# A change to a kernel

A Trainium2 kernel in raw Bass. Each change is traced through the code before it is run; then its result is given, and at the end why.

## The inputs

From the reference program:

~~~python
D_MODEL = 2048
BATCH = 1
SEQ = 512
DEPTH = 1
DEC_BATCH = 8
DEC_SEQ = 8
PAST_LEN = 4096
PAGE_SIZE = 128
D_MIX = D_MODEL
HEAD_DIM = 128
A_WIDTH = D_MIX // 2
A_HEADS = A_WIDTH // HEAD_DIM
B_WIDTH = D_MIX - A_WIDTH
B_GROUPS = B_WIDTH // HEAD_DIM
CHUNK = 128
CONV_W = 3
D_FF = ((8 * D_MODEL) // 3 + 255) // 256 * 256
IN_COLS = 2 * A_WIDTH + 3 * B_WIDTH
EPS = 1e-6
kernel_name = "hybrid_chunk_sgu_shortconv_convffn_step"
_drawn_inputs = setup_inputs
def setup_inputs(seed: int = 0) -> dict:
    key = jax.random.key(seed)
    ks = jax.random.split(key, 24)
    f32 = jnp.float32
    nrm = lambda k, s, sc=1.0: (jax.random.normal(k, s, f32) * sc)
    gain = lambda k, s: 1.0 + 0.1 * jax.random.normal(k, s, f32)
    return {
        "x_prompt": nrm(ks[0], (BATCH, SEQ, D_MODEL)),
        "x_sample": nrm(ks[1], (DEC_BATCH, DEC_SEQ, D_MODEL)),
        "state_conv_mix": nrm(ks[2], (DEPTH, DEC_BATCH, CONV_W - 1, B_WIDTH)),
        "state_conv_ffn": nrm(ks[3], (DEPTH, DEC_BATCH, CONV_W - 1, D_FF)),
        "norm_mix_g": gain(ks[4], (DEPTH, D_MODEL)),
        "w_in": nrm(ks[5], (DEPTH, D_MODEL, IN_COLS), D_MODEL ** -0.5),
        "sgu_norm_g": gain(ks[6], (DEPTH, A_WIDTH)),
        "w_s": nrm(ks[7], (DEPTH, A_HEADS, CHUNK, CHUNK), CHUNK ** -0.5),
        "b_s": gain(ks[8], (DEPTH, A_HEADS, CHUNK)),
        "conv_mix_w": nrm(ks[9], (DEPTH, CONV_W, B_WIDTH), CONV_W ** -0.5),
        "conv_mix_b": nrm(ks[10], (DEPTH, B_WIDTH), 0.01),
        "out_norm_a_g": gain(ks[11], (DEPTH, A_WIDTH)),
        "out_norm_b_g": gain(ks[12], (DEPTH, B_WIDTH)),
        "w_out": nrm(ks[13], (DEPTH, D_MIX, D_MODEL), D_MIX ** -0.5),
        "norm_ffn_g": gain(ks[14], (DEPTH, D_MODEL)),
        "w_gate": nrm(ks[15], (DEPTH, D_MODEL, D_FF), D_MODEL ** -0.5),
        "w_up": nrm(ks[16], (DEPTH, D_MODEL, D_FF), D_MODEL ** -0.5),
        "conv_ffn_w": nrm(ks[17], (DEPTH, CONV_W, D_FF), CONV_W ** -0.5),
        "conv_ffn_b": nrm(ks[18], (DEPTH, D_FF), 0.01),
        "w_down": nrm(ks[19], (DEPTH, D_FF, D_MODEL), D_FF ** -0.5),
        "final_norm_g": gain(ks[20], (D_MODEL,)),
    }
def setup_inputs(seed=0):
    import zlib
    import numpy as np
    out = dict(_drawn_inputs(seed))
    spreads = {}
    factors = {'conv_mix_b': 8.0, 'conv_ffn_b': 8.0}
    for name, (base, spread) in spreads.items():
        noise = np.random.default_rng([zlib.crc32(name.encode()), seed]).standard_normal(out[name].shape)
        drawn = base * np.exp(spread * noise) if base else spread * noise
        out[name] = __import__('jax').numpy.asarray(drawn.astype(out[name].dtype))
    for name, factor in factors.items():
        out[name] = (out[name] * factor).astype(out[name].dtype)
    return out
~~~

## The kernel

This version passes the check below. Parts that the changes do not touch are left out, as marked.

~~~python
from contextlib import ExitStack
import concourse.bass as bass
from concourse import mybir
F32 = mybir.dt.float32
F32R = mybir.dt.float32r
ALU = mybir.AluOpType
ACT = mybir.ActivationFunctionType
ds = bass.ds
P = 128
def build_layer(nc, x_prompt, x_sample, state_conv_mix, state_conv_ffn, norm_mix_g, w_in, sgu_norm_g,
                w_s, b_s, conv_mix_w, conv_mix_b, out_norm_a_g, out_norm_b_g, w_out, norm_ffn_g,
                w_gate, w_up, conv_ffn_w, conv_ffn_b, w_down, final_norm_g,
# ... lines 13 to 18 left out
    assert w_s.shape[2] == P and AW % P == 0 and conv_mix_b.shape[1] == AW and DM == 2 * AW
    SAMP = NB * NS
    T = SEQ + SAMP
    HALF = T // 2
# ... lines 23 to 25 left out
    FT = FF // P
    PK = KT // 2
    PJ = KT // 2
    STD = 4
    PAIRS = FT // 2
# ... lines 31 to 46 left out
    with ctx:
        def psum(name, shape):
            return ctx.enter_context(nc.psum_tensor(name, shape, F32))
        def sem(name):
            return ctx.enter_context(nc.semaphore(name))
# ... lines 52 to 55 left out
        def sb(name, shape, dt=F32, at=None):
            n = 4
            for s in shape[1:]:
                n *= s
            n = -(-n // 32) * 32
            off = place[0] if at is None else at
            if at is None:
                place[0] += n
                assert place[0] <= base + ARENA, (name, place[0] - base)
            return nc.alloc_sbuf_tensor_at(name, shape, dt, offset=off)
# ... lines 66 to 68 left out
        h_at = place[0]
# ... lines 70 to 91 left out
        FORM = 2 * PJ * HALF * 4
        assert place[0] <= n_at + 2 * FORM and h_at + 4 * FORM == n_at
        place[0] = n_at + 2 * FORM
# ... lines 95 to 109 left out
        stage = sb("stage", [P, 2, 2, HALF], F32R, at=rms_at)
# ... lines 111 to 116 left out
        assert 3 * HALF <= (4 + 2 * NB) * FT
        ffn_stage = sb("ffn_stage", [P, 7, P], at=zpad_at)
        mix_stage = sb("mix_stage", [P, 2, P], at=zpad_at + 3584)
        facc = sb("facc", [P, T], at=zpad_at)
        ident = sb("ident", [P, P])
        ones_r = sb("ones_r", [P, P], F32R)
        ones = ones_r[:, :].bitcast(F32)
        mix_rows = sb("mix_rows", [P, ROWS, HEADS])
        vecs = sb("vecs", [P, 104])
        small = sb("small", [P, 32])
        ffn_rows = sb("ffn_rows", [P, ROWS, FT], at=place[0])
        rows_end = place[0] + ROWS * FT * 4
        scaled = sb("scaled", [P, T])
        vec_nat = sb("vec_nat", [P, P], at=vn_at)
        mixst_nat = sb("mixst_nat", [P, P], at=vn_at + P * 4)
        mixst = sb("mixst", [P, 2 * NB, HEADS])
        sel = sb("sel", [P, NB, NS])
        assert max(rows_end, place[0]) <= base + ARENA
        hq = sb("hq", [P, 4, 2, PJ, HALF], F32R, at=h_at)
        tq = sb("tq", [P, 2, 2, PJ, HALF], F32R, at=n_at)
# ... lines 137 to 143 stand in the diff
        down1 = sb("down1", [P, JM, 2, 2, P], at=w_hi_at + 8192)
        down_v1 = sb("down_v1", [P, 3, 2, 2, P], at=h_at + 2 * FORM + 8192)
        dw_hi = sb("dw_hi", [P, 4, JM, P], F32R, at=w_hi_at)
# ... lines 147 to 153 stand in the diff
        ssq_nat = small[:, 0:TB + 1]
        rms_nat = small[:, 8:8 + TB + 1]
        eps_t = small[:, 16:17]
        blk_mask = small[0:SAMP, 24:24 + NB]
        xg_bufs = [scaled, u_gelu, rms, rb]
        fin_g = [rms, rb]
        fin_sq = [u_gelu, vn]
        G_MIX, G_FFN, G_FIN, G_SGU, G_OUT, MIX_W, MIX_B = 0, 16, 32, 48, 56, 72, 96
        ps = psum("ps", [P, 8, 512])
        def pair(p, half):
            return ps[:, 2 * p + half, 0:HALF]
        def xq(js, e, half):
            return X[:, :, :].rearrange("p (j e) (h t) -> p j e h t", e=2, h=2)[:, js, e, half, :]
        def xqr(js, e, half):
            return Xr[:, :, :].rearrange("p (j e) (h t) -> p j e h t", e=2, h=2)[:, js, e, half, :]
        T_BANK, SSQ_BANK, MIX_BANK = 4, 5, 6
        t_samp = ps[0:SAMP, 7, 0:128]
# ... lines 171 to 174 left out
        lo_ready = sem("lo_ready")
# ... lines 176 to 203 left out
        act_stored = sem("act_stored")
# ... lines 205 to 237 left out
        vn_ready = sem("vn_ready")
        v_t = sem("v_t")
        v_ready = sem("v_ready")
        v_out = [sem(f"v_out{i}") for i in range(2)]
        mix_done = sem("mix_done")
        mix_read = sem("mix_read")
        y_raw = sem("y_raw")
        y_sq = sem("y_sq")
        y_ready = sem("y_ready")
        yhi_ready = sem("yhi_ready")
        ylo_ready = sem("ylo_ready")
        z_ready = sem("z_ready")
        pads_ready = sem("pads_ready")
        rows_saved = sem("rows_saved")
        tap2_done = sem("tap2_done")
        tap1_done = sem("tap1_done")
        conv_done = sem("conv_done")
# ... lines 255 to 260 stand in the diff
        rows_staged = sem("rows_staged")
        rows_out = sem("rows_out")
        fsq_ready = sem("fsq_ready")
        fg_ready = sem("fg_ready")
        facc_done = sem("facc_done")
        f_t = sem("f_t")
        f_ready = sem("f_ready")
        fssq_done = sem("fssq_done")
        frms_ready = sem("frms_ready")
        frrms_ready = sem("frrms_ready")
        out_d = sem("out_d")
        out_a = sem("out_a")
        stored = sem("stored")
        stored_sp = sem("stored_sp")
        scratch = nc.dram_tensor("xT_scratch", [P, KT * T], F32).ap()
        xp, xs = x_prompt[0], x_sample.rearrange("b s d -> (b s) d")
        zs = zpad[:, 2 + SEQ:ZP].rearrange("p (b t) -> p b t", b=NB)
        def samp8(ap):
            return ap.rearrange("p (b t) -> p b t", b=NB)
        def conv_samp(buf):
            return buf[:, SEQ:SEQ + NB * (NS + 2)].rearrange("p (b t) -> p b t", b=NB)[:, :, 2:NS + 2]
        assert CV == SEQ + NB * (NS + 2)
        def xg_of(kq, n):
            return xg_bufs[kq][:, 0:4 * n].rearrange("p (k t) -> p k t", k=4)
        x2_scratch = nc.dram_tensor("x2_scratch", [P, KT * T], F32).ap()
        act_scratch = nc.dram_tensor("act_scratch", [P, NQ * PAIRS * T], F32).ap()
        act_forms = act_scratch.rearrange("p (t j s) -> p t j s", t=NQ, j=PAIRS)
        def visit(v):
            f0, n = CHUNKS[v // VISITS]
            return f0, n, v % VISITS
        def down_buf(v):
            return down_v1 if v == 1 else (down0, down1)[v % 2]
        def down_sum(v):
            n = visit(v)[1]
            return down_s0[:, 0:n] if v == 0 else down_s[:, v % 2, 0:n]
        def down_form(v, k):
# ... lines 297 to 302 stand in the diff
        def first_piece(i, u):
            return i * (4 * NQ) + (N0 - 4 * NQ + NQ * u)
        def banks(v):
            if v < LAST_V:
                b = 4 * (v % 2)
                return b, b + 1, b + 2, b + 3
            a, c, d = ((0, 2, 3), (2, 3, 0), (3, 0, 2))[(v - LAST_V) % 3]
            return a, 1, c, d
        block = ctx.enter_context(nc.Block())
        @block.sync
        def _(sp):
            def load(q, c, src, first=False):
                if not first:
                    sp.wait_ge(lo_ready, q - 1)
                dst = raw[:, c % 2]
                if len(src.shape) == 3 and src.shape[2] != P:
                    dst = dst.rearrange("p (k j) c -> p k (j c)", k=4)
                sp.dma_start(dst, src).then_inc(raw_landed[c % 2], 16)
# ... lines 321 to 324 left out
            def tile2(w, n, q, first=False):
                for half in range(2):
                    load(q + half, half, col(w, n, half), first=first)
            sp.dma_start(vec_nat[0:KT, :], norm_mix_g[0].rearrange("(t c) -> t c", c=P)).then_inc(gain_landed, 16)
            for tb in range(TB + 1):
                if tb < TB:
                    sp.dma_start(x_nat[tb][:, :], xp[tb * P:(tb + 1) * P, :]).then_inc(xnat_landed[tb], 16)
                else:
                    sp.dma_start(x_nat[tb][0:SAMP, :], xs).then_inc(xnat_landed[tb], 16)
                if tb == 2:
                    tile2(w_in, HEADS, 0, first=True)
            tile2(w_in, HEADS + 1, 2)
            with sp.Fori(1, HEADS // 2) as i:
                for s in range(2):
                    tile2(w_in, i * 2 + (HEADS + s), i * 4 + 2 * s)
            with sp.Fori(0, HEADS // 2) as i:
                for s in range(2):
                    tile2(w_in, i * 2 + s, i * 4 + (2 * HEADS + 2 * s))
            with sp.Fori(0, HEADS) as i:
                for s, part in enumerate((4, 3, 2)):
                    tile2(w_in, i + part * HEADS, i * 6 + (4 * HEADS + 2 * s))
            with sp.Fori(0, KT) as i:
# ... lines 347 to 353 left out
            def quad_loads(i, u, first=False):
                n, f = first_piece(i, u), i * 4 + u
                if first:
                    sp.wait_ge(lo_ready, n - 1)
                else:
                    sp.wait_ge(lo_ready, n - 2)
                sp.dma_start(raw[:, 0], wpart(w_gate, f, 0)).then_inc(raw_landed[0], 16)
                if first:
                    sp.wait_ge(lo_ready, n)
                sp.dma_start(raw[:, 1], wpart(w_gate, f, 1)).then_inc(raw_landed[1], 16)
                if first:
                    sp.wait_ge(b12_read, 1)
                else:
                    sp.wait_ge(lo_ready, n - 1)
                sp.dma_start(raw_c[:, :, :], wpart(w_up, f, 0)).then_inc(c_landed, 16)
                if not first:
                    sp.wait_ge(lo_ready, n)
                sp.dma_start(raw_d[:, :, :], wpart(w_up, f, 1)).then_inc(d_landed, 16)
            for u in range(4):
                quad_loads(1, u, first=u == 0)
            with sp.Fori(2, FT // 4) as i:
                for u in range(4):
                    quad_loads(i, u)
            for v in range(VISITS * len(CHUNKS)):
                f0, n, g = visit(v)
                sp.wait_ge(lo_ready, N_LAST + 5 if v < 2 else D0 + NQ * (v - 1))
                sp.dma_start(down_buf(v)[:, 0:n].rearrange("p j e n c -> p (j e) (n c)"),
                             w_down[0][2 * f0 * P:2 * (f0 + n) * P, g * 2 * P:(g + 1) * 2 * P].rearrange(
                                 "(k p) c -> p k c", p=P)).then_inc(down_landed[v % 2], 16)
            for n, tb in enumerate((1, 3)):
                sp.wait_ge(out_a, n + 1)
                sp.dma_start(y_prompt[0][tb * P:(tb + 1) * P, :], out_nat[:, tb, :]).then_inc(stored_sp, 16)
            sp.wait_ge(rows_out, 5 * 16)
            sp.wait_ge(v_out[0], 16 * HEADS // 2)
            sp.wait_ge(v_out[1], 16 * HEADS // 2)
            sp.wait_ge(stored_sp, 2 * 16)
            sp.wait_ge(stored, 3 * 16)
        @block.gpsimd
        def _(pool):
            g = nc.gpsimd
            g.memset(ident[:, :], 0.0).then_inc(consts_ready, 1)
            g.memset(mix_rows[:, :, :].rearrange("p r t -> p (r t)"), 1.0).then_inc(consts_ready, 1)
            g.memset(small[:, :], EPS).then_inc(consts_ready, 1)
            pool.wait_ge(consts_ready, 3)
            g.affine_select(out=ident[:, :], in_=ident[:, :], compare_op=ALU.not_equal, fill=1.0, base=0,
# ... lines 399 to 472 left out
                save_rows(i, mix_rows, i)
            for s in range(4):
                pool.wait_ge(ylo_ready, 4 * s + 4)
                g.dma_start(X[:, 4 * s:4 * s + 4, :].rearrange("p k t -> p (k t)"),
                            scratch[:, 4 * s * T:(4 * s + 4) * T]).then_inc(resid_in, 16)
            pool.wait_ge(ssq_done, KT + 2)
            g.memset(acc[:, :], 0.0).then_inc(acc_done, 1)
            pool.wait_ge(acc_done, 2 * HEADS + 2)
            def spill(m, out):
                g.dma_start(x2_scratch[:, ds(m * T, T)],
                            X[:, ds(m, 1), :].rearrange("p a t -> p (a t)")).then_inc(out, 16)
            with pool.Fori(0, 12) as m:
                square_sum(m, (tile_read, m + (IN_TILES + 1)), m * 2 + (2 * HEADS + 2), x2_out[0])
            for m in range(12, KT - 1):
                square_sum(m, (tile_read, m + (IN_TILES + 1)), m * 2 + (2 * HEADS + 2), x2_out[1])
            pool.wait_ge(tile_read, IN_TILES + KT)
            spill(KT - 1, x2_out[1])
# ... lines 490 to 498 stand in the diff
                save_rows(f + HEADS, ffn_rows, f)
            pads_ffn(0)
            rows_ffn(0)
            pads_ffn(1)
            store_act(0, 0)
            rows_ffn(1)
            pads_ffn(2)
            store_act(0, 1)
            rows_ffn(2)
            pads_ffn(3)
            store_act(0, 2)
            store_act(0, 3)
            store_act(1, 0)
            rows_ffn(3)
            pads_ffn(4)
            store_act(1, 1)
            def quad_after_odd(q, j, first=False):
                if not first:
# ... lines 517 to 525 left out
            quad_after_odd(4, 1, first=True)
# ... lines 527 to 534 left out
            quad_after_odd(FT - 4, PAIRS - 3)
            quad_after_even(FT - 3, PAIRS - 2)
            quad_after_odd(FT - 2, PAIRS - 2)
            store_act(PAIRS - 1, 0)
            def load_form(k, *free):
                f0, n = CHUNKS[k // NQ]
                pool.wait_ge(*free)
                g.dma_start(slots[k % 12][:, 0:n].bitcast(F32).rearrange("p j s t -> p (j s t)"),
                            act_forms[:, k % NQ, f0:f0 + n, :].rearrange("p j s -> p (j s)")
                            ).then_inc(form_landed[k % 12], 16)
            def load_x(n):
                g.dma_start(X[:, 4 * n:4 * n + 4, :].rearrange("p k t -> p (k t)"),
                            x2_scratch[:, 4 * n * T:(4 * n + 4) * T]).then_inc(x_back[n], 16)
            def sums13(v):
                pool.wait_ge(down_landed[v % 2], 16 * (v // 2 + 1))
                if v == 1:
                    pool.wait_ge(piece_done, D0)
                g.tensor_tensor(down_sum(v), down_form(v, 6), down_form(v, 5), ALU.add).then_inc(s13_ready, 1)
                g.tensor_tensor(down_form(v, 6), down_form(v, 0), down_form(v, 6), ALU.subtract).then_inc(s13_ready, 1)
            def snap_add(v, n, ready, j, half):
                pool.wait_ge(ready, v + 1)
                xt = X[:, j, half * HALF:(half + 1) * HALF]
                g.tensor_tensor(xt, xt, snaps[:, n, :], ALU.add).then_inc(snap_added, 1)
            def fin_sum(j):
# ... lines 559 to 565 stand in the diff
            rows_ffn(FT - 1)
            pool.wait_ge(piece_done, D0)
            load_x(0)
            store_act(PAIRS - 1, 1)
            load_x(1)
            for v in range(VISITS * len(CHUNKS)):
                ch, gv = v // VISITS, v % VISITS
                if v == 1:
                    pool.wait_ge(rows_staged, 1)
                    g.dma_start(new_ffn_prompt[0, 0].rearrange("r (t c) -> (r t) c", c=P), ffn_stage[0:2 * FT, 0, :]).then_inc(rows_out, 16)
                    rows = new_ffn_sample[0].rearrange("b k (t c) -> (b k t) c", c=P)
                    g.dma_start(rows[0:5 * P, :].rearrange("(n p) c -> p n c", p=P), ffn_stage[:, 1:6, :]).then_inc(rows_out, 16)
                    g.dma_start(rows[5 * P:2 * NB * FT, :], ffn_stage[0:2 * NB * FT - 5 * P, 6, :]).then_inc(rows_out, 16)
                    g.dma_start(new_mix_prompt[0, 0].rearrange("r (t c) -> (r t) c", c=P), mix_stage[0:16, 0, :]).then_inc(rows_out, 16)
                    g.dma_start(new_mix_sample[0].rearrange("b k (t c) -> (b k t) c", c=P), mix_stage[:, 1, :]).then_inc(rows_out, 16)
                if v == 2:
                    pool.wait_ge(rows_out, 5 * 16)
                    g.memset(facc[:, :], 0.0).then_inc(facc_done, 1)
# ... lines 584 to 591 left out
                snap_add(v, 1, p5_snap, 2 * gv + 1, 1)
                if v + 1 < VISITS * len(CHUNKS):
                    sums13(v + 1)
                if v > LAST_V:
                    fin_sum(2 * gv - 1)
                snap_add(v, 2, u2_snap, 2 * gv, 1)
                if v in (0, 1):
                    load_x(v + 2)
                if v == 1:
                    store_act(PAIRS - 1, 2)
                    for k in (7, 8):
                        load_form(k, piece_done, N_LAST + 5)
                if v == 2:
                    for k in (9, 10):
                        load_form(k, lo_ready, D0 + 2 * NQ)
                    load_form(11, piece_done, N_LAST + 4)
                if v == 3:
# ... lines 609 to 615 stand in the diff
                    for t in (5, 6):
                        load_form(NQ * (ch + 1) + t, piece_done, D0 + NQ * v + t - 4)
            fin_sum(KT - 2)
            fin_sum(KT - 1)
            for n, tb in enumerate((0, 2, 4)):
                pool.wait_ge(out_d, n + 1)
                if tb < TB:
                    g.dma_start(y_prompt[0][tb * P:(tb + 1) * P, :], out_nat[:, tb, :]).then_inc(stored, 16)
                else:
                    g.dma_start(y_sample.rearrange("b s d -> (b s) d"), out_nat[0:SAMP, tb, :]).then_inc(stored, 16)
        @block.scalar
        def _(act):
            a = nc.scalar
            def split_hi(q, c, free=None):
                if free is not None:
                    act.wait_ge(*free)
                act.wait_ge(raw_landed[c % 2], landed(q, c))
                a.activation(w_hi[:, c % 4], raw[:, c % 2], ACT.Copy).then_inc(hi_ready, 1)
            def down_hi(m):
# ... lines 635 to 638 left out
                elif k == 1:
                    act.wait_ge(s13_ready, 2 * v + 1)
                elif k in (3, 4):
                    act.wait_ge(s24_ready, 2 * v + k - 2)
                elif k == 6:
                    act.wait_ge(s13_ready, 2 * v + 2)
                a.activation(dw_hi[:, m % 4, 0:visit(v)[1]], down_form(v, k), ACT.Copy).then_inc(hi_ready, 1)
            def landed(q, c):
                return (q - c % 2) * 8 + 16
            def root(n, scale, prev):
                act.wait_ge(ssq_done, n)
                if prev is not None:
                    act.wait_ge(*prev)
# ... lines 652 to 654 left out
            a.activation(vecs[:, 0:KT], ps[:, 1, 0:KT], ACT.Copy).then_inc(vec_ready, 1)
            def x_hi(u):
# ... lines 657 to 659 left out
                a.activation(h_hi[:, 4 * kq:4 * kq + 4, tb * P:tb * P + n], xg_of(kq, n),
                             ACT.Copy).then_inc(xhi_ready, 1)
# ... lines 662 to 667 left out
            for tb in range(TB + 1):
                n = P if tb < TB else SAMP
                for kq in range(4):
                    u = 4 * tb + kq
                    x_hi(u)
                    a.activation(X[:, 4 * kq:4 * kq + 4, tb * P:tb * P + n],
                                 ps[:, 4 + kq, 0:4 * n].rearrange("p (k t) -> p k t", k=4),
                                 ACT.Copy).then_inc(xT_copied, 1)
# ... lines 676 to 678 left out
                elif tb == 2:
# ... lines 680 to 682 left out
                    a.activation(vecs[:, KT:], ps[:, 2, KT:104], ACT.Copy).then_inc(vec_ready, 1)
                    a.activation(mixst[:, :, :].rearrange("p r t -> p (r t)"), ps[:, 2, 128:256],
                                 ACT.Copy).then_inc(vec_ready, 1)
                elif tb == 3:
# ... lines 687 to 694 left out
            a.activation(rb[:, 0:SEQ], ps[:, SSQ_BANK, :], ACT.Copy)
            a.activation(rb[:, SEQ:T], ssq_samp, ACT.Copy).then_inc(rms_ready, 1)
# ... lines 697 to 712 left out
            for n in range(2):
                a.activation(wsT[:, 4 * n:4 * n + 4, :].rearrange("p h i -> p (h i)"), ps[:, 4 + n, :],
                             ACT.Copy).then_inc(param_ready, 1)
            a.activation(ffnv[:, 0:11, :].rearrange("p r t -> p (r t)"), ps[:, 6, 0:11 * FT],
                         ACT.Copy).then_inc(param_ready, 1)
            a.activation(ffnv[:, 11:, :].rearrange("p r t -> p (r t)"), ps[:, 7, 0:9 * FT],
                         ACT.Copy).then_inc(param_ready, 1)
# ... lines 720 to 727 left out
            def v_store(i, s):
                act.wait_ge(v_t, i + 1)
                a.activation(v_nat[:, s, 0:TB, :].rearrange("p b d -> p (b d)"), ps[:, T_BANK, :], ACT.Copy)
                a.activation(v_nat[0:SAMP, s, TB, :], t_samp, ACT.Copy).then_inc(v_ready, 1)
# ... lines 732 to 750 left out
            def tap2(k, w, b, prev):
                act.wait_ge(z_ready, k + 1)
                act.wait_ge(pads_ready, k + 1)
                if prev is not None:
                    act.wait_ge(*prev)
                a.activation(cv[:, :], zpad[:, 2:ZP], ACT.Identity, bias=b, scale=w).then_inc(tap2_done, 1)
            def group_b(i, c, first=False, last=False):
# ... lines 758 to 760 left out
                tap2(i, vecs[:, ds(i + (MIX_W + 16), 1)], vecs[:, ds(i + MIX_B, 1)],
                     None if first else (y_raw, i + HEADS))
                split2_hi(q + 6, c + 2, q + 3)
                if last:
# ... lines 765 to 767 left out
            group_b(0, 0, first=True)
# ... lines 769 to 773 left out
            group_b(HEADS - 1, 2, last=True)
            def y_hi(k):
                act.wait_ge(y_ready, k + 1)
                a.activation(h_hi[:, ds(k, 1), :].rearrange("p a t -> p (a t)"),
                             X[:, ds(k, 1), :].rearrange("p a t -> p (a t)"), ACT.Copy).then_inc(yhi_ready, 1)
# ... lines 779 to 792 left out
            a.activation(sq[:, :], X[:, KT - 1, :], ACT.Square).then_inc(xsq_ready, 1)
            split_hi(G0 + 3, 3, (piece_done, G0))
            root(3 + KT, 1.0 / DM, (y_ready, KT))
            for half in range(2):
                for j in range(PJ):
                    act.wait_ge(xn_ready, half * KT + 2 * j + 2)
                    a.activation(hq[:, 2 * half:2 * half + 2, 0, j, :], X[:, 2 * j:2 * j + 2, half * HALF:(half + 1) * HALF],
                                 ACT.Copy).then_inc(hqhi_ready, 1)
            def tap2_ffn(f):
                tap2(f + HEADS, ffnv[:, 2, ds(f, 1)], ffnv[:, 3, ds(f, 1)], (act_prod, f))
            def silu(f):
                act.wait_ge(conv_done, f + (HEADS + 1))
                a.activation(cv[:, :], cv[:, :], ACT.Silu).then_inc(silu_done, 1)
            def act_hi(j, r, first=False):
                if r == 0:
                    act.wait_ge(act_sub, j * 4 + 1)
                elif r == 1:
# ... lines 810 to 818 stand in the diff
                return i * 64 + (u * 16 + 16 - 64)
            def sums(i, u, k):
                return i * 16 + (u * 4 + k - 16)
            def form_hi(i, u, t):
                n = first_piece(i, u) + t
                c = (N0 + NQ * u + t) % 4
                act.wait_ge(piece_done, n - 3)
                if t == 0:
                    act.wait_ge(raw_landed[0], a_landed(i, u))
                    form = raw[:, 0]
                elif t == 1:
                    act.wait_ge(raw_landed[1], a_landed(i, u))
                    form = raw[:, 1]
                elif t == 2:
                    act.wait_ge(sum_done, sums(i, u, 1))
                    form = raw_e
                elif t == 3:
                    act.wait_ge(sum_done, sums(i, u, 3))
                    form = raw[:, 0]
                elif t == 4:
                    act.wait_ge(sum_done, sums(i, u, 4))
                    form = raw[:, 1]
                elif t == 5:
# ... lines 842 to 846 left out
                a.activation(w_hi[:, c], form if t in (0, 1, 3, 4) else form[:, :, :], ACT.Copy).then_inc(hi_ready, 1)
            def t_form_hi(dst, x, subs):
                for h in range(2):
                    js = slice(4 * h, 4 * h + 4)
                    act.wait_ge(t_sub, subs - 1 + h)
                    a.activation(dst(js), x(js), ACT.Copy).then_inc(t_hi, 1)
            def std_quad(q):
# ... lines 854 to 863 left out
                a.activation(zpad[:, 2:2 + HALF], ps[:, b, 0:HALF], ACT.Copy)
                a.activation(zpad[:, 2 + HALF:2 + SEQ], ps[:, b + 1, 0:SEQ - HALF], ACT.Copy)
                a.activation(zs[:, :, 2:], samp8(ps[:, b + 1, SEQ - HALF:HALF]), ACT.Copy).then_inc(z_ready, 1)
# ... lines 867 to 869 left out
                elif q == STD - 1:
# ... lines 871 to 876 left out
                elif q == 2:
                    act_hi(0, 2)
                    act.wait_ge(t_lo, 4)
                    t_form_hi(lambda js: xqr(js, 0, 0), lambda js: xq(js, 0, 1), 8)
                    act_hi(0, 3)
                if q < STD - 1:
                    split2_hi(n + 6, 2, n + 3)
                    act_hi(q // 2, q % 2, first=q == 0)
                else:
                    act_hi(q // 2, q % 2)
# ... lines 887 to 889 left out
                elif q == 2:
# ... lines 891 to 894 left out
            def quad(i, u, prev=True, last=False):
                q = i * 4 + u
                j = i * 2 + (-1, 0, 0, 1)[u]
                n = first_piece(i, u)
                b = 4 * (u % 2)
                form_hi(i, u, 3)
                if prev:
                    silu(q - 1)
                    s4(q - 1, n, 4 - b)
                act.wait_ge(piece_done, n + 1)
                act.wait_ge(z_ready, q + HEADS)
                a.activation(snap[:, :], ps[:, b, 0:HALF], ACT.Copy).then_inc(s1_done, 1)
                form_hi(i, u, 4)
                if prev and u % 2 == 0:
                    act_hi(j, 1)
                form_hi(i, u, 5)
                act.wait_ge(piece_done, n + 3)
                if u % 2 == 0:
                    act.wait_ge(act_ready, j * 4 + 2)
# ... lines 914 to 920 stand in the diff
                if last:
                    down_hi(0)
                    tap2_ffn(q)
                    down_hi(1)
                    down_hi(2)
                else:
                    for t in range(3):
                        form_hi(*((i, u + 1) if u < 3 else (i + 1, 0)), t)
                    if u % 2 == 0:
                        act_hi(j, 3)
                    tap2_ffn(q)
            def s4(q, n, b):
                act.wait_ge(piece_done, n)
                a.activation(up_sum[:, 0:HALF], ps[:, b + 3, 0:HALF], ACT.Copy).then_inc(s4_done, 1)
            for u in range(4):
                quad(1, u, prev=u > 0)
            with act.Fori(2, FT // 4 - 1) as i:
                for u in range(4):
                    quad(i, u)
            for u in range(4):
                quad(FT // 4 - 1, u, last=u == 3)
            silu(FT - 1)
            s4(FT - 1, D0, 4)
            down_hi(3)
            act_hi(PAIRS - 1, 1)
            def rows_stage():
                act.wait_ge(rows_t, 1)
                a.activation(ffn_stage[:, 0:4, :].rearrange("p n c -> p (n c)"), ps[:, 4, :], ACT.Copy)
                a.activation(ffn_stage[:, 4:7, :].rearrange("p n c -> p (n c)"), ps[:, 5, 0:3 * P], ACT.Copy)
                a.activation(mix_stage[0:16, 0, :], ps[0:16, 6, 0:P], ACT.Copy)
                a.activation(mix_stage[:, 1, :], ps[:, 6, P:2 * P], ACT.Copy).then_inc(rows_staged, 1)
            def bank_snap(v, n, k, bank, done):
                act.wait_ge(piece_done, D0 + NQ * v + k + 1)
                if v >= 1:
                    act.wait_ge(snap_added, 3 * (v - 1) + n + 1)
                a.activation(snaps[:, n, :], ps[:, bank, 0:HALF], ACT.Copy).then_inc(done, 1)
            def last_tile(j, read):
                act.wait_ge(bank_read, read)
                if j >= 2:
# ... lines 960 to 966 stand in the diff
                a.activation(fin_g[j % 2][:, :], X[:, j, :], ACT.Copy, scale=vecs[:, G_FIN + j:G_FIN + j + 1]).then_inc(fg_ready, 1)
            for v in range(VISITS * len(CHUNKS)):
                gv, m = v % VISITS, NQ * v
                bank_a, bank_b = banks(v)[0:2]
                if v >= 1:
                    down_hi(m + 3)
                bank_snap(v, 0, 0, bank_a, p1_snap)
                down_hi(m + 4)
                if v > LAST_V:
                    last_tile(2 * gv - 1, 4 * v)
                bank_snap(v, 1, 1, bank_b, p5_snap)
                down_hi(m + 5)
                down_hi(m + 6)
                bank_snap(v, 2, 3, bank_a, u2_snap)
                if v == 0:
                    rows_stage()
                elif v == 1:
                    act_hi(PAIRS - 1, 2)
                elif v == 3:
                    act_hi(PAIRS - 1, 3)
# ... lines 987 to 1001 left out
            for tb in (1, 3):
                a.activation(out_nat[:, tb, :], out_nat[:, tb, :], ACT.Copy,
                             scale=rms_nat[:, tb:tb + 1]).then_inc(out_a, 1)
        @block.vector
        def _(dve):
# ... lines 1007 to 1063 left out
            def v_tile(t, s, first=False):
                dve.wait_ge(piece_done, t * 2 + 2)
                if not first:
                    dve.wait_ge(gelu_done, t)
                times_rb(scaled, s, tile_read)
            for t in range(2):
                v_tile(t, t, first=t == 0)
# ... lines 1071 to 1166 left out
            def group_b(i, first, c, last=False):
# ... lines 1168 to 1170 left out
                if first:
# ... lines 1172 to 1178 left out
                if first:
# ... lines 1180 to 1187 left out
                if last:
# ... lines 1189 to 1194 left out
                if last:
# ... lines 1196 to 1202 left out
                if not last:
# ... lines 1204 to 1210 left out
            group_b(HEADS - 1, False, 2, last=True)
# ... lines 1212 to 1242 left out
                v.reciprocal(rb[:, hs], rms[:, hs]).then_inc(rrms_ready, 1)
                dve.wait_ge(rrms_ready, 3 + KT + half)
                def pair_lo(j):
                    dve.wait_ge(hqhi_ready, half * PJ + j + 1)
                    v.tensor_tensor(hq[:, 2 * half:2 * half + 2, 1, j, :], X[:, 2 * j:2 * j + 2, hs],
                                    hq[:, 2 * half:2 * half + 2, 0, j, :].bitcast(F32), ALU.subtract).then_inc(hq_ready, 1)
                for j in range(PJ):
                    if half == 0 and j == 0:
                        dve.wait_ge(x2_out[0], 12 * 16)
                    if half == 0 and j == 6:
                        dve.wait_ge(x2_out[1], 4 * 16)
                    for k in (2 * j, 2 * j + 1):
                        v.scalar_tensor_tensor(out=X[:, k, hs], in0=X[:, k, hs], scalar=vecs[:, G_FFN + k:G_FFN + k + 1],
                                               in1=rb[:, hs], op0=ALU.mult, op1=ALU.mult).then_inc(xn_ready, 1)
                    if j >= 1:
                        pair_lo(j - 1)
                pair_lo(PJ - 1)
# ... lines 1260 to 1268 stand in the diff
                v.tensor_tensor(ue[:, 1, :], ue[:, 2, :], ue[:, 0, :], ALU.subtract).then_inc(act_sub, 1)
            def act_t32(j):
                dve.wait_ge(act_prod, j * 2 + 2)
                v.tensor_tensor(ue[:, 2, :], ue[:, 4, :], ue[:, 2, :], ALU.subtract).then_inc(act_sub, 1)
                v.tensor_tensor(ue[:, 1, :], ue[:, 4, :], ue[:, 1, :], ALU.subtract).then_inc(act_sub, 1)
            def act_t4(j):
                dve.wait_ge(act_sub, j * 4 + 3)
                dve.wait_ge(act_ready, j * 4 + 2)
                v.tensor_tensor(ue[:, 0, :], ue[:, 1, :], ue[:, 0, :], ALU.subtract).then_inc(act_sub, 1)
            def t_form(dst, in0, in1, done):
                for h in range(2):
                    js = slice(4 * h, 4 * h + 4)
                    if done is t_lo:
                        dve.wait_ge(t_hi, t_count[0] + 1)
                        t_count[0] += 1
                    v.tensor_tensor(dst(js), in0(js), in1(js), ALU.subtract).then_inc(done, 1)
            t_count = [0]
# ... lines 1286 to 1307 left out
            for q in range(STD):
# ... lines 1309 to 1318 left out
                elif q == 2:
# ... lines 1320 to 1344 left out
                elif q == 1:
# ... lines 1346 to 1348 left out
                elif q == 2:
# ... lines 1350 to 1367 left out
            def quad(i, u, prev=True, last=False):
# ... lines 1369 to 1374 left out
                if prev:
# ... lines 1376 to 1382 left out
                if prev and u % 2 == 0:
# ... lines 1384 to 1388 left out
                v.tensor_tensor(zpad[:, 2:2 + HALF], ps[:, b + 2, 0:HALF], snap[:, :], ALU.add).then_inc(c11_done, 1)
                form_lo(i, u, 6)
                if not last:
                    form_lo(*nxt, 0)
                act_lo(j, 0 if u % 2 else 2)
                if not last:
# ... lines 1395 to 1400 left out
                v.tensor_tensor(zpad[:, 2 + HALF:2 + SEQ], ps[:, b + 1, 0:m], snap[:, 0:m], ALU.add)
                v.tensor_tensor(zs[:, :, 2:], samp8(ps[:, b + 1, m:HALF]), samp8(snap[:, m:HALF]),
                                ALU.add).then_inc(z_ready, 1)
                if last:
# ... lines 1405 to 1415 left out
                if not last:
# ... lines 1417 to 1428 left out
            for u in range(4):
                quad(1, u, prev=u > 0)
# ... lines 1431 to 1433 left out
            for u in range(4):
                quad(FT // 4 - 1, u, last=u == 3)
# ... lines 1436 to 1440 left out
            times_gate(FT - 1, PAIRS - 1, 1)
            act_t32(PAIRS - 1)
            down_lo(3)
            act_lo(PAIRS - 1, 1)
            act_t4(PAIRS - 1)
# ... lines 1446 to 1469 left out
            for vi in range(NV):
# ... lines 1471 to 1495 left out
                if vi == 1:
                    act_lo(PAIRS - 1, 2)
                elif vi == 3:
                    act_lo(PAIRS - 1, 3)
# ... lines 1500 to 1512 left out
        def _(pe):
# ... lines 1514 to 1518 left out
            def gemm(q, c, p, q1=None, mid=None, q3=None):
                for half in range(2):
                    cols = slice(half * HALF, (half + 1) * HALF)
                    for s in range(2):
                        if half == 0:
                            pe.wait_ge(lo_ready, q + s + 1)
                        for k in range(PK):
                            kk = s * PK + k
                            last = three(pair(p, half), w_hi[:, (c + s) % 4, k, :], w_lo[:, (c + s) % 4, k, :],
                                         h_hi[:, kk, cols], h_lo[:, kk, cols], kk == 0, kk == KT - 1)
                        if half == 1:
                            last.then_inc(piece_done, 1)
# ... lines 1531 to 1533 left out
            def gemm2_by_k(q, ready, after):
                for kk in range(KT):
                    s, k = kk // PK, kk % PK
                    pe.wait_ge(ready, kk + 1)
                    for tile in range(2):
# ... lines 1539 to 1541 left out
                        for half in range(2):
                            cols = slice(half * HALF, (half + 1) * HALF)
                            last = three(pair(tile, half), w_hi[:, c, k, :], w_lo[:, c, k, :],
                                         h_hi[:, kk, cols], h_lo[:, kk, cols], kk == 0, kk == KT - 1)
                        if k == PK - 1:
                            last.then_inc(piece_done, 1)
# ... lines 1548 to 1555 left out
            def x_transposes(tb):
                n = P if tb < TB else SAMP
                pe.wait_ge(xnat_landed[tb], 16)
                for kq in range(4):
# ... lines 1560 to 1562 left out
                    for k in range(4):
                        last = te.transpose(ps[:, 4 + kq, k * n:(k + 1) * n],
                                            x_nat[tb][0:n, (4 * kq + k) * P:(4 * kq + k + 1) * P], ident[0:n, 0:n])
                    last.then_inc(x_t, 1)
# ... lines 1567 to 1578 left out
            def params_t():
# ... lines 1580 to 1583 left out
                for r in range(4 + 2 * NB):
                    b, c = (6, r) if r < 11 else (7, r - 11)
                    last = te.transpose(ps[:, b, c * FT:(c + 1) * FT], ffn_nat[:, r, :], ident[0:FT, 0:FT])
                last.then_inc(param_t, 1)
# ... lines 1588 to 1593 left out
            assert HALF <= 3 * P
            for half in range(2):
                cols = slice(half * HALF, (half + 1) * HALF)
                pe.wait_ge(xlo_ready, 4 * 3 if half == 0 else 4 * (TB + 1))
                for tile in range(2):
                    if half == 0 and tile == 1:
                        pe.wait_ge(vec_ready, 3)
                    for s in range(2):
# ... lines 1602 to 1604 left out
                        for k in range(PK):
                            kk = s * PK + k
                            last = three(pair(tile, half), w_hi[:, c, k, :], w_lo[:, c, k, :],
                                         h_hi[:, kk, cols], h_lo[:, kk, cols], kk == 0, kk == KT - 1)
                        if half == 1:
                            last.then_inc(piece_done, 1)
# ... lines 1611 to 1621 left out
            def v_transposes(i, first=False):
                pe.wait_ge(vn_ready, i + 1)
                if not first:
# ... lines 1625 to 1638 left out
            def y_ssq(n):
# ... lines 1640 to 1642 left out
                for cols, out in ((slice(0, SEQ), ps[:, SSQ_BANK, :]), (slice(SEQ, T), ssq_samp)):
                    te.matmul(out, ones_r[:, :], sq_hi[:, cols], start=True, stop=False)
                    last = te.matmul(out, ones_r[:, :], sq_lo[:, cols], start=False, stop=True)
                last.then_inc(ssq_done, 1)
# ... lines 1647 to 1654 left out
            v_transposes(0, first=True)
# ... lines 1656 to 1696 left out
            def first_quad():
                for half in range(2):
                    for s in range(2):
                        for k in range(PK):
# ... lines 1701 to 1703 left out
                            for tile in range(2):
# ... lines 1705 to 1707 left out
                                last = three(ps[:, 2 * tile + half, 0:HALF], w_hi[:, c, k, :], w_lo[:, c, k, :],
                                             hq[:, 2 * half + e, 0, j, :], hq[:, 2 * half + e, 1, j, :], kk == 0, kk == KT - 1)
                                if half == 1 and k == PK - 1:
                                    last.then_inc(piece_done, 1)
            def std_quad(q):
# ... lines 1713 to 1716 left out
                for tile in range(2):
                    for half in halves:
                        for s in range(2):
# ... lines 1720 to 1722 left out
                            for k in range(PK):
                                kk = s * PK + k
                                e, j = kk % 2, kk // 2
                                last = three(ps[:, b + 2 * tile + half, 0:HALF], w_hi[:, c, k, :], w_lo[:, c, k, :],
                                             hq[:, 2 * half + e, 0, j, :], hq[:, 2 * half + e, 1, j, :], kk == 0, kk == KT - 1)
                            if half == halves[1]:
                                last.then_inc(piece_done, 1)
                            elif q == STD - 1 and tile == 1 and s == 1:
                                last.then_inc(b12_read, 1)
# ... lines 1732 to 1745 left out
            def product(i, u, t, bank, start, stop):
# ... lines 1747 to 1749 left out
                for j in range(PJ):
# ... lines 1751 to 1753 left out
                    last = te.matmul(out, w_lo[:, c, j, :], b_form(t, 0, j), start=False, stop=stop and j == PJ - 1,
                                     skip_group_check=True)
                last.then_inc(piece_done, 1)
            def quad(i, u, first=False):
                q = i * 4 + u
                b = 4 * (u % 2)
                if first and u < 2:
# ... lines 1761 to 1765 left out
                if first and u == 0:
                    pe.wait_ge(t_lo, 2)
                product(i, u, 2, b + 1, True, False)
                if first and u == 0:
# ... lines 1770 to 1774 left out
                if first and u == 0:
# ... lines 1776 to 1779 left out
            for u in range(4):
                quad(1, u, first=True)
# ... lines 1782 to 1794 left out
            def down_product(vi, k, bank, start, stop):
# ... lines 1796 to 1801 left out
                act_f = slots[form % 12]
                out = ps[:, bank, 0:HALF]
                for j in range(n):
                    te.matmul(out, dw_hi[:, m % 4, j, :], act_f[:, j, 0, :], start=start and j == 0, stop=False, skip_group_check=True)
                    te.matmul(out, dw_hi[:, m % 4, j, :], act_f[:, j, 1, :], start=False, stop=False, skip_group_check=True)
                    last = te.matmul(out, dw_lo[:, m % 4, j, :], act_f[:, j, 0, :], start=False, stop=stop and j == n - 1,
                                     skip_group_check=True)
                last.then_inc(piece_done, 1)
# ... lines 1810 to 1819 left out
            for vi in range(VISITS * len(CHUNKS)):
# ... lines 1821 to 1824 left out
                elif vi > LAST_V:
                    pe.wait_ge(bank_read, 4 * vi - 3)
                elif vi >= 2:
# ... lines 1828 to 1840 left out
                elif vi > LAST_V:
# ... lines 1842 to 1852 left out
            for tb in range(TB + 1):
                n = P if tb < TB else SAMP
                last = te.matmul(ps[0:n, 0, tb:tb + 1], facc[:, tb * P:tb * P + n], ones[:, 0:1], start=True, stop=True)
            last.then_inc(fssq_done, 1)
# ... lines 1857 to 1877 left out
~~~

## The check

Each version is built for the chip and then run in the instruction-level simulator with its race detector on. The run must end, and the outputs must be finite and agree with the reference within bounds. A version can fail by a data race, a semaphore race, a deadlock, NaN or inf, wrong values, a read of memory that it has not written, or a refusal by the build. The simulator fills memory that was never written with NaN and refuses most reads of bytes that still belong to an earlier tile. The race detector takes semaphore waits and drains, with what follows from them, as order. Queue order serves between TensorE's matmuls and transposes, except in the row-tile case below; on another engine it does not order a compute instruction's write after an earlier compute instruction's read, whatever the distance. It also counts as data races, when nothing orders them, two engines on one PSUM bank and 32-partition quadrant, reads included; two matmuls from different row tiles of one tiling mode into one bank and quadrant; and two Pool instructions in which different Q7 cores both read or both write the same 16 partitions, the cores being counted from each operand's start partition. A wait on an engine's compute instruction covers its earlier compute instructions. Most reads of SBUF or PSUM bytes last written under another tensor's name are refused, padding included.

## Change 1, to the kernel above

~~~diff
--- before.py
+++ after.py
@@ -137,7 +137,8 @@
         raw_c = sb("raw_c", [P, PK, P], at=h_at + 2 * FORM)
         raw_d = sb("raw_d", [P, PK, P], at=h_at + 2 * FORM + 4096)
         raw_e = sb("raw_e", [P, PK, P], at=h_at + 2 * FORM + 8192)
-        snap = sb("snap", [P, HALF], at=h_at + 2 * FORM + 16384)
+        snap = sb("snap", [P, HALF], at=h_at + 2 * FORM + 17280)
+        stage_b = sb("stage_b", [P, 2, 2, HALF], F32R, at=h_at + 2 * FORM + 12288)
         SLOT = JM * 2 * HALF * 4
         slots = [sb(f"form{n}", [P, JM, 2, HALF], F32R, at=h_at + n * SLOT) for n in (0, 1, 2, 3, 9, 10, 8, 7, 6, 4, 5, 11)]
         down0 = sb("down0", [P, JM, 2, 2, P], at=raw_at)
@@ -147,7 +148,7 @@
         dw_lo = sb("dw_lo", [P, 4, JM, P], F32R, at=w_lo_at)
         down_s = sb("down_s", [P, 2, JM, P], at=w_lo_at + 8192)
         down_s0 = sb("down_s0", [P, 3, P], at=h_at + 2 * FORM + 14336)
-        assert 2 * FORM + 14336 + 3 * P * 4 <= 2 * FORM + 16384 and len(slots) * SLOT == 6 * FORM
+        assert 2 * FORM + 14336 + 3 * P * 4 <= 2 * FORM + 17280 and len(slots) * SLOT == 6 * FORM
         out_nat = sb("out_nat", [P, TB + 1, DM], at=h_at + 4 * SLOT)
         x_nat.append(sb("x_nat4", [P, DM], at=zpad_at))
         rv = psq
@@ -255,6 +256,7 @@
         silu_done = sem("silu_done")
         act_prod = sem("act_prod")
         act_sub = sem("act_sub")
+        stage_b_out = sem("stage_b_out")
         acthi_ready = sem("acthi_ready")
         act_ready = sem("act_ready")
         rows_t = sem("rows_t")
@@ -297,6 +299,9 @@
             n = visit(v)[1]
             e, odd = ((0, 0), None, (1, 0), (0, 0), (1, 0), (1, 1), (0, 1))[k] or (0, 0)
             return down_sum(v) if k == 1 else down_buf(v)[:, 0:n, e, odd, :]
+        def act_stage(j, r):
+            own = r == 2 and not (isinstance(j, int) and j in (0, PAIRS - 1))
+            return (stage_b if own else stage)[:, 0:1 if r == 3 else 2], own
         def act_round(r):
             return ((ue[:, 0:2, :], slice(0, 2)), (ue[:, 0:5:4, :], slice(2, 5, 2)),
                     (ue[:, 1:3, :], slice(3, 7, 3)), (ue[:, 0:1, :], slice(5, 6)))[r]
@@ -490,9 +495,10 @@
             def store_act(j, r):
                 to = act_round(r)[1]
                 pool.wait_ge(act_ready, j * 4 + (r + 1))
+                st, own = act_stage(j, r)
                 g.dma_start(act_forms[:, to, ds(j, 1), :].rearrange("p t a s -> p t (a s)"),
-                            stage[:, 0:1 if r == 3 else 2].bitcast(F32).rearrange("p n s t -> p n (s t)")
-                            ).then_inc(act_stored, 16)
+                            st.bitcast(F32).rearrange("p n s t -> p n (s t)")
+                            ).then_inc(stage_b_out if own else act_stored, 16)
             def pads_ffn(f):
                 conv_pads(f + HEADS, ffn_state(f))
             def rows_ffn(f):
@@ -559,7 +565,8 @@
                 pool.wait_ge(fsq_ready, j + 1)
                 pool.wait_ge(facc_done, j + 1)
                 g.tensor_tensor(facc[:, :], facc[:, :], fin_sq[j % 2][:, :], ALU.add).then_inc(facc_done, 1)
-            pool.wait_ge(act_stored, 16 * 4 * (PAIRS - 1))
+            pool.wait_ge(act_stored, 16 * (3 * PAIRS - 2))
+            pool.wait_ge(stage_b_out, 16 * (PAIRS - 2))
             for k in range(7):
                 load_form(k, piece_done, N_LAST + (1, 1, 2, 2, 3, 4, 3)[k])
             sums13(0)
@@ -609,7 +616,7 @@
                     store_act(PAIRS - 1, 3)
                 if 1 <= ch < len(CHUNKS) - 1 and gv < 5:
                     if ch == len(CHUNKS) - 2 and gv == 0:
-                        pool.wait_ge(act_stored, 16 * 4 * PAIRS)
+                        pool.wait_ge(act_stored, 16 * (3 * PAIRS + 2))
                     k = NQ * (ch + 1) + gv
                     load_form(k, piece_done, D0 + NQ * (VISITS * ch - 1) + (k - 12) % NQ + 1)
                 if ch < len(CHUNKS) - 1 and gv == VISITS - 1:
@@ -810,9 +817,17 @@
                     act.wait_ge(act_prod, j * 2 + 2)
                 else:
                     act.wait_ge(act_sub, j * 4 + (r + 1))
-                if not first:
-                    act.wait_ge(act_stored, j * 64 + 16 * r)
-                a.activation(stage[:, 0:1 if r == 3 else 2, 0, :], act_round(r)[0], ACT.Copy).then_inc(acthi_ready, 1)
+                st, own = act_stage(j, r)
+                if own:
+                    if not first:
+                        act.wait_ge(stage_b_out, j * 16 - 16)
+                elif isinstance(j, int) and j == 0:
+                    if not first:
+                        act.wait_ge(act_stored, 16 * r)
+                else:
+                    last = isinstance(j, int) and j == PAIRS - 1
+                    act.wait_ge(act_stored, j * 48 + 16 * (r + 1 - (r == 3 and not last)))
+                a.activation(st[:, :, 0, :], act_round(r)[0], ACT.Copy).then_inc(acthi_ready, 1)
             def a_landed(i, u):
                 return i * 64 + (u * 16 + 16 * (G0 // 2 + 2 * STD + 1) - 64)
             def cd_landed(i, u):
@@ -914,7 +929,7 @@
                 act.wait_ge(act_prod, q)
                 a.activation(up_sum[:, HALF:T], ps[:, b + 1, 0:HALF], ACT.Copy).then_inc(s5_done, 1)
                 form_hi(i, u, 6)
-                act_hi(j, 0 if u % 2 else 2)
+                act_hi(j, 0 if u % 2 else 2, first=not prev)
                 act.wait_ge(piece_done, n + 4)
                 act.wait_ge(c11_done, q - (STD - 1))
                 a.activation(snap[:, :], ps[:, b, 0:HALF], ACT.Copy).then_inc(s2_done, 1)
@@ -960,7 +975,7 @@
                     act.wait_ge(facc_done, j)
                 else:
                     act.wait_ge(facc_done, 1)
-                    act.wait_ge(act_stored, 16 * 4 * PAIRS)
+                    act.wait_ge(act_stored, 16 * (3 * PAIRS + 2))
                 a.activation(fin_sq[j % 2][:, :], X[:, j, :], ACT.Square).then_inc(fsq_ready, 1)
                 if j >= 2:
                     act.wait_ge(f_t, j - 1)
@@ -1260,9 +1275,9 @@
             def gate_conv(f):
                 conv_taps(f + HEADS, ffnv[:, 1, ds(f, 1)], ffnv[:, 0, ds(f, 1)])
             def act_lo(j, r):
-                n = 1 if r == 3 else 2
+                st = act_stage(j, r)[0]
                 dve.wait_ge(acthi_ready, j * 4 + (r + 1))
-                v.tensor_tensor(stage[:, 0:n, 1, :], act_round(r)[0], stage[:, 0:n, 0, :].bitcast(F32),
+                v.tensor_tensor(st[:, :, 1, :], act_round(r)[0], st[:, :, 0, :].bitcast(F32),
                                 ALU.subtract).then_inc(act_ready, 1)
             def act_t1(j):
                 dve.wait_ge(act_prod, j * 2 + 1)
~~~

### Trace

1. The hunks, in order.
   - `snap` moves from offset 16384 to 17280 of the block at `h_at + 2 * FORM`. `stage_b` is new at offset 12288.
   - The assert bound for `down_s0` follows `snap`.
   - The semaphore `stage_b_out` is new.
   - `act_stage(j, r)` picks `stage_b` for r == 2, except for literal j 0 or PAIRS-1.
   - `store_act` reads that buffer and increments `stage_b_out` or `act_stored`.
   - Pool's wait before the form loads is split in two, and the two totals of `act_stored` change.
   - `act_hi` gets new waits, and the quad call passes `first=not prev`.
   - `act_lo` uses the chosen buffer.

2. Sizes. T = 576, HALF = 288, FT = 44, PAIRS = 22, and FORM = 2*8*288*4 = 18432. `stage_b` takes 2*2*288*4 = 4608 bytes, so it covers 12288..16896. `snap` takes 1152 bytes and covers 17280..18432, which ends exactly at the block. `raw_e` covers 8192..12288. These three do not meet. F32R operands in SBUF with fp32 arithmetic are the form that `stage` already has, so the operands are legal.

3. Which other names placed in the printed lines cover 12288..16896?
   - `hq[:, 2]` covers the whole block.
   - `down_v1`, [P,3,2,2,P] at +8192, takes 6144 bytes and covers 8192..14336.
   - `down_s0` covers 14336..15872.
   - 12*SLOT = 6*FORM gives SLOT = 9216. Positions 4 and 5 are forms 9 and 10, and position 5 covers 9216..18432.
   - `out_nat` starts at 4*SLOT, later in time.

   Each needs an order against `stage_b`.

4. Are the counts right? Stores on `act_stored`: four for j = 0, three for each of j = 1..20, four for j = 21. That gives 4 + 60 + 4 = 68 = 3*22+2, and 64 = 3*22-2 before the last pair. `stage_b_out` gets 20 stores, matching PAIRS-2. All totals agree.

5. Waits in `act_hi`.
   - j=1, r=0: 48+16 = 64, the four stores of pair 0.
   - j=2, r=0: 96+16 = 112, seven stores (4+3).
   - j=2, r=3: 96+48 = 144, nine stores, the last being (2,1).
   - j=21, r=0: 1008+16 = 1024, 64 stores.
   - j=21, r=2: 1056, 66 stores. r=3: 1072, 67 stores.
   - On `stage_b`, j=1 skips the wait because quad(1,0) has prev False. j=2 waits for 16, and j=20 for 304, i.e. 19 stores.

   Each wait asks only for stores of earlier rounds, so these counts likely cannot deadlock. Each buffer has at most one store in flight, so no partial 16s mix on one semaphore.

6. Do the engines agree on the buffer? ACT and DVE compute j from `i * 2 + (-1, 0, 0, 1)[u]`. It is an expression in the Fori (i = 2..9), an int for i = 1 and i = 10. At i = 10 the values are 19, 20, 20, 21. Pool uses the literals PAIRS-2 and PAIRS-1 at the end and 0 and 1 at the start. Literals 1, 19 and 20 are own everywhere. The loops left out cannot hold j = 0 or 21, since those stores are printed apart. They agree.

7. First `stage_b` write against matmul reads of `hq[:, 2]`. It happens in quad(1,0), after `form_hi` of the `raw_c` forms. The load of `raw_c` into the same region waits for `b12_read`, and its data reaches ACT through `c_landed` and `sum_done`. `snap` is also written in this block, before it, on the same engine. The order follows.

8. Last `stage_b` use against the later names. The last own round is (20, 2): ACT writes it in quad(10,2) after `form_hi(i, u, 6)`, DVE writes the low half in the same quad, then Pool issues the store once `act_ready` is 83. That DMA reads 12288..16896 and increments `stage_b_out` to 320.

   `down_s0`: written by `sums13(0)` on Pool, after `pool.wait_ge(stage_b_out, 16 * (PAIRS - 2))`, i.e. 320. That is closed. Forms 9 and 10 come later on Pool and are closed too.

9. `down_v1`: who orders its load behind the store's read? SP, at v = 1, issues `sp.dma_start(down_buf(v)...)` after `sp.wait_ge(lo_ready, N_LAST + 5 ...)`. Nothing else stands there, and the hunk list leaves SP untouched. The definition of `N_LAST` is left out. Its use fits the first piece of the last quad: `down0` over `raw` is free once the low half of t = 4 is done, which is N_LAST + 5. `lo_ready` at that value means DVE has finished the fifth low form of quad(10,3). This proves that ACT and DVE are done with `stage_b`, not that the DMA has read it.

10. Could something earlier in that chain cover the store's completion? `stage_b_out` is waited on in two places only: in `act_hi` for own rounds, where the last value is 304 (j = 20, before its own write), and on Pool at 320. `act_hi(21, 2)` is not own. `act_hi(20, 3)` now waits for 20*48+48 = 1008 on `act_stored`, which ends at (20,1); it no longer asks for (20,2). `act_hi(21, 0)` asks for (20,3), but ACT reaches it after `form_hi(i, u, 6)`, later than the fifth form. Even that would not help, since the Trainium skill (DMA: Bandwidth & Descriptors) says that a DMA's completion is shown only by its own semaphore's full increment, not by a later DMA of the same queue.

11. Pool's 320 wait does not gate SP either, for SP reads only `lo_ready`. A Pool increment that DVE waits for before the fifth form shows at most that the store was issued. So the `down_v1` write to 12288..14336 and the store's read of the same bytes are unordered. Chunk 0 has n = 3 by the sizes of `down_v1` and `down_s0`, so the load writes all the way to 14336. In the version before, these bytes held no stage, and `stage` itself lay at `rms_at`.

12. Remaining places. The moved `snap` ends at 18432, still inside position 5 and clear of `down_s0`; the orders that served it before apply to the same engines. For `ue`, `act_lo` still waits for `acthi_ready`; the DVE lines that rewrite it are partly left out and are not judged.

13. Weighing: counts, sizes and buffer choice hold. The fault is the load of `down_v1` over the tail of the last `stage_b` store, with no wait on `stage_b_out`. In time the store would usually finish first, so values would probably survive, but the race detector goes by order and should report the pair. The forecast is a data race, reported near the start of the down projection.

Verdict before the run: it fails with a data race (chance of passing: 9 in 100).

### Result

The version failed with a data race.

~~~text
RaceCondition: Single-core race (core 0)
WRITE(down_v1_118) without proper synchronization with prior op READ(stage_b_103) that updates stage_b_out to 320, but this WRITE only waited on stage_b_out >= 304. Both are SDMA packets (numbered per (queue, engine) ring, over the whole run, in the order their producers registered them): prior is packets on SWDGE queue 0 (qPoolDynamic) engines 0,1,2,3,4,5,6,7,8,9,10,11,12,13,14,15 (#127 on engine 0); current is packets on HWDGE queue of SP (qSPDynamicHW) engines 0,1,2,3,4,5,6,7,8,9,10,11,12,13,14,15 (#295 on engine 0): different DMA queues, and nothing but a waited semaphore orders packets ac [cut]
Prior Instruction I-1052 :  PL DMACopy wait:S[act_ready]>=83 out=[dt.float32@act_scratch_set+49536:[[88704, 128], [38016, 2], [1, 576]]] in=[dt.float32@stage_b_103_set:[[1152, 128], [576, 2], [1, 576]]] queue=qPoolDynamic mode=Copy oob_is_err=True cce_op=AluOpType.bypass single_packet=False ant_dge_precooked=False  update:S[stage_b_out]+=16
Current Instruction I-482 :  SP DMACopy wait:S[lo_ready]>=406 out=[dt.float32@down_v1_118_set:[[1536, 128], [256, 6], [1, 256]]] in=[dt.float32@in_w_down_dram_set+256:[[2048, 128], [262144, 6], [1, 256]]] queue=qSPDynamicHW mode=Copy oob_is_err=True cce_op=AluOpType.bypass single_packet=False ant_dge_precooked=True  update:S[down_landed1]+=16
~~~

## Trying a fix

Step 11 found this pair: I-1052 is the (20, 2) store of step 8, which raises `stage_b_out` to 320, and I-482 is the `down_v1` load at v = 1, waiting on `lo_ready` 406. Of `stage_b_out` it inherits only ACT's 304. The message's end is cut.

~~~diff
--- before.py
+++ after.py
@@ -383,4 +383,6 @@
                 f0, n, g = visit(v)
                 sp.wait_ge(lo_ready, N_LAST + 5 if v < 2 else D0 + NQ * (v - 1))
+                if v == 1:
+                    sp.wait_ge(stage_b_out, 16 * (PAIRS - 2))
                 sp.dma_start(down_buf(v)[:, 0:n].rearrange("p j e n c -> p (j e) (n c)"),
                              w_down[0][2 * f0 * P:2 * (f0 + n) * P, g * 2 * P:(g + 1) * 2 * P].rearrange(
~~~

The wait for 320 counts all 20 stores from `stage_b`, so the load follows the last read. Pool issues that store before it needs anything from v = 1, so no cycle arises. Forms 9 and 10 and `down_s0` already follow Pool's wait for 320. The remaining risk is a hidden fault in the last pair, perhaps at `ue`, whose DVE lines are partly left out; the earlier pairs of the same shape likely ran before this report. Chance of passing: 85 in 100.

The patched version passed the check.

The run confirms that waiting for the last of `stage_b`'s 20 stores is enough in the simulator; the patched version was not run on a chip. The patch cures the fault and keeps the whole change. It gives up only the freedom of the v = 1 load to overlap that store, which the shared bytes forbid. The forecast's point on the earlier pairs and `ue` rested on left-out lines and was marked likely; the pass shows no fault there.

## Why change 1 failed

The rule is in the Trainium skill (DMA: Bandwidth & Descriptors): nothing orders DMAs across queues, and only the full semaphore count shows completion. Before the change the bytes 12288..14336 held no stage, so no store read them, and `lo_ready` alone was enough for the load. A chip has the hazard too: a late store would write w_down bytes into `act_scratch`. Whether timing ever exposes it there is not run.

The trace in hindsight. The forecast was right, and by the real cause. Steps 9 to 11 decided it, and they hold except for the last sentence of step 10. That sentence is too strong for a read: within one ring, that is one queue of one DMA engine, a later packet's write comes after an earlier packet's read. The (20, 3) store goes out on the same Pool queue over the same 128 partitions, so its full count on all 16 engines would have shown that the (20, 2) store had read `stage_b`. The verdict stands, because `lo_ready` at the load does not follow a wait for (20, 3) either. The `[256, 6]` in the message settles n = 3, which step 11 took from buffer sizes. Step 9's reading of `N_LAST` rested on a left-out definition; the message shows 406 for `N_LAST + 5`. Step 7 leaned on left-out `c_landed` lines, and step 12 on orders that are not printed; the patched version leaves these places alone and passes, which supports both in the simulator. Step 13's "values would probably survive" stays not run.

To carry over. When a DMA-read staging buffer is placed over bytes that are reused later, list every later writer on every queue and check that each comes after the last store's read, for example through a wait for that store's full semaphore count or for something ordered after the read; a wait on one issuing engine covers a load issued by another only if that load is ordered behind the wait.
